# A change to a kernel

A Trainium2 kernel in Tile. Each change is traced through the code before it is run; then its result is given, and at the end why.

## The inputs

From the reference program:

~~~python
D_MODEL = 1024
BATCH = 1
SEQ = 512
DEPTH = 2
DEC_BATCH = 1
DEC_SEQ = 256
PAST_LEN = 128
N_MIXERS = 2
N_ATTN_LAYERS = (DEPTH + 1) // 2
N_CONV_LAYERS = DEPTH // 2
HEAD_DIM = 64
N_HEADS = D_MODEL // HEAD_DIM
N_KV_HEADS = N_HEADS // 4
Q_PER_KV = N_HEADS // N_KV_HEADS
WINDOW = 128
BLOCK = 128
N_BUCKETS = 32
MAX_DISTANCE = 128
CONV_WIDTH = 3
D_FF = 4 * D_MODEL
PLE_DIM = 256
EPS = 1e-6
NEG_INF = -1e30
kernel_name = "hybrid_swa_shortconv_encoder"
_drawn_inputs = setup_inputs
def setup_inputs(seed: int = 0) -> dict:
    key = jax.random.key(seed)
    ks = jax.random.split(key, 20)
    f32 = jnp.float32
    D = D_MODEL
    qkv_w = (N_HEADS + 2 * N_KV_HEADS) * HEAD_DIM
    def nrm(k, shape, scale):
        return jax.random.normal(k, shape, f32) * scale
    return {
        "x_prompt": nrm(ks[0], (BATCH, SEQ, D), 1.0),
        "x_sample": nrm(ks[1], (DEC_BATCH, DEC_SEQ, D), 1.0),
        "p_prompt": nrm(ks[2], (DEPTH, BATCH, SEQ, PLE_DIM), 1.0),
        "p_sample": nrm(ks[3], (DEPTH, DEC_BATCH, DEC_SEQ, PLE_DIM), 1.0),
        "rel_bias": nrm(ks[4], (N_BUCKETS, N_HEADS), 0.3),
        "attn_w_qkv": nrm(ks[5], (N_ATTN_LAYERS, D, qkv_w), D ** -0.5),
        "attn_w_o": nrm(ks[6], (N_ATTN_LAYERS, N_HEADS * HEAD_DIM, D), (N_HEADS * HEAD_DIM) ** -0.5),
        "attn_sink": nrm(ks[7], (N_ATTN_LAYERS, N_HEADS), 0.5),
        "conv_w_in": nrm(ks[8], (N_CONV_LAYERS, D, 3 * D), D ** -0.5),
        "conv_w": nrm(ks[9], (N_CONV_LAYERS, CONV_WIDTH, D), CONV_WIDTH ** -0.5),
        "conv_w_out": nrm(ks[10], (N_CONV_LAYERS, D, D), D ** -0.5),
        "mlp_w_up": nrm(ks[11], (DEPTH, D, D_FF), D ** -0.5),
        "mlp_w_down": nrm(ks[12], (DEPTH, D_FF, D), D_FF ** -0.5),
        "ple_w_gate": nrm(ks[13], (DEPTH, D, D), D ** -0.5),
        "ple_w_proj": nrm(ks[14], (DEPTH, PLE_DIM, D), PLE_DIM ** -0.5),
        "norm_mix": 1.0 + nrm(ks[15], (DEPTH, D), 0.05),
        "norm_mlp": 1.0 + nrm(ks[16], (DEPTH, D), 0.05),
        "norm_ple": 1.0 + nrm(ks[17], (DEPTH, D), 0.05),
        "final_norm": 1.0 + nrm(ks[18], (D,), 0.05),
    }
def setup_inputs(seed=0):
    import zlib
    import numpy as np
    out = dict(_drawn_inputs(seed))
    spreads = {}
    factors = {'attn_sink': 54.835, 'norm_ple': 6.243}
    for name, (base, spread) in spreads.items():
        noise = np.random.default_rng([zlib.crc32(name.encode()), seed]).standard_normal(out[name].shape)
        drawn = base * np.exp(spread * noise) if base else spread * noise
        out[name] = __import__('jax').numpy.asarray(drawn.astype(out[name].dtype))
    for name, factor in factors.items():
        out[name] = (out[name] * factor).astype(out[name].dtype)
    return out
~~~

## The kernel

This version passes the check below.

~~~python
from contextlib import ExitStack
import numpy as np
import concourse.bass as bass
import concourse.tile as tile
from concourse import mybir
from concourse._compat import with_exitstack
from concourse.masks import make_identity
F32 = mybir.dt.float32
F32R = mybir.dt.float32r
AF = mybir.ActivationFunctionType
ALU = mybir.AluOpType
AX = mybir.AxisListType
PSUM = bass.MemoryType.PSUM
DRAM = bass.MemoryType.DRAM
P = 128
D = 1024
KB = D // P
SEQS = (512, 256)
T = sum(SEQS)
HEADS, KV, HD = 16, 4, 64
REP = HEADS // KV
FF = 4096
PLE = 256
EPS = 1e-6
NEG = -1e30
CH = 1024
FG = 4
NG = FF // (FG * P)
SKEW = 511
@with_exitstack
def trunk_kernel(ctx: ExitStack, tc: tile.TileContext, a: dict, out: bass.AP):
    nc = tc.nc
    act, dve, pe = nc.scalar, nc.vector, nc.tensor
    const = ctx.enter_context(tc.tile_pool(name="const", bufs=1))
    main = ctx.enter_context(tc.tile_pool(name="main", bufs=1))
    slots = ctx.enter_context(tc.tile_pool(name="slots", bufs=2))
    wp = ctx.enter_context(tc.tile_pool(name="wp", bufs=2))
    stat = ctx.enter_context(tc.tile_pool(name="stat", bufs=1))
    tmp = ctx.enter_context(tc.tile_pool(name="tmp", bufs=3))
    dram = ctx.enter_context(tc.tile_pool(name="dram", bufs=1, space=DRAM))
    vec = const.tile([P, 7 * KB + 3 * KB], F32, name="vec")
    nc.scalar.dma_start(vec[:], a["vec"][:])
    def gain(i, m):
        return vec[:, i * KB + m : i * KB + m + 1]
    def tap(t, m):
        return vec[:, (7 + t) * KB + m : (7 + t) * KB + m + 1]
    sink = const.tile([P, HEADS], F32, name="sink")
    nc.scalar.dma_start(sink[:], a["sink"][:].broadcast_to([P, HEADS]))
    nsink = const.tile([P, HEADS], F32, name="nsink")
    dve.tensor_scalar(nsink[:], sink[:], -1.0, None, ALU.mult)
    ident = const.tile([P, P], F32, name="ident")
    make_identity(nc, ident[:])
    ones32 = const.tile([P, P], F32, name="ones32")
    dve.memset(ones32[:], 1.0)
    ones = const.tile([P, P], F32R, name="ones")
    dve.tensor_copy(ones[:], ones32[:])
    eps = const.tile([P, 1], F32, name="eps")
    dve.memset(eps[:], EPS)
    def split(hi, lo, src):
        act.activation(hi, src, AF.Copy)
        dve.tensor_tensor(lo, src, hi.bitcast(F32), ALU.subtract)
    def weight(src, shape, tag="", bufs=2):
        raw = wp.tile([P, CH], F32, name="wraw", bufs=3)
        nc.sync.dma_start(raw[:], src)
        hi = wp.tile([P, CH], F32R, tag="whi" + tag, name="whi", bufs=bufs)
        lo = wp.tile([P, CH], F32R, tag="wlo" + tag, name="wlo", bufs=bufs)
        split(hi[:], lo[:], raw[:])
        n0, n1 = shape
        return (
            hi[:].rearrange("p (k m) -> p k m", k=n0),
            lo[:].rearrange("p (k m) -> p k m", k=n0),
        )
    def group(ps, terms, start=True, stop=True):
        n = len(terms)
        for i, (wh, wl, xh, xl) in enumerate(terms):
            for j, (w, x) in enumerate(((wh, xh), (wh, xl), (wl, xh))):
                o = 0
                for s in SEQS:
                    pe.matmul(
                        ps[:, o : o + s],
                        lhsT=w,
                        rhs=x[:, o : o + s],
                        start=start and i == 0 and j == 0,
                        stop=stop and i == n - 1 and j == 2,
                    )
                    o += s
    def terms_of(w, xs, col=0):
        hi, lo = w
        return [
            (hi[:, k, col : col + P], lo[:, k, col : col + P], xs[:, 0, k, :], xs[:, 1, k, :])
            for k in range(hi.shape[1])
        ]
    class Norm:
        def __init__(self, i, name):
            self.i, self.name = i, name
            self.xs = slots.tile([P, 2, KB, T], F32R, tag="S", name=f"xs_{name}")
            self.acc = stat.tile([P, T], F32, tag="acc", name=f"acc_{name}")
        def block(self, m, xb):
            g = gain(self.i, m)
            hi, lo = self.xs[:, 0, m, :], self.xs[:, 1, m, :]
            act.activation(hi, xb, AF.Copy, scale=g)
            dve.scalar_tensor_tensor(lo, xb, g, hi.bitcast(F32), ALU.mult, ALU.subtract)
            self.square(m, xb)
        def square(self, m, xb):
            if m == 0:
                act.activation(self.acc[:], xb, AF.Square)
            else:
                sq = tmp.tile([P, T], F32, tag="t", name="sq")
                act.activation(sq[:], xb, AF.Square)
                dve.tensor_tensor(self.acc[:], self.acc[:], sq[:], ALU.add)
        def rstd(self, psum, tag="mm", bufs=None):
            ah = tmp.tile([P, T], F32R, tag="t", name="ah")
            al = tmp.tile([P, T], F32R, tag="t", name="al")
            split(ah[:], al[:], self.acc[:])
            ss = psum.tile([P, 1024], F32, tag=tag, name="ss", bufs=bufs)
            o = 0
            for s in SEQS:
                pe.matmul(ss[:, o : o + s], lhsT=ones[:], rhs=ah[:, o : o + s], start=True, stop=False)
                pe.matmul(ss[:, o : o + s], lhsT=ones[:], rhs=al[:, o : o + s], start=False, stop=True)
                o += s
            act.preload_act_table_set("natural_log_exp_and_others")
            v = tmp.tile([P, T], F32, tag="t", name="v")
            dve.tensor_scalar(v[:], ss[:, :T], 1.0 / D, EPS, ALU.mult, ALU.add)
            ln = tmp.tile([P, T], F32, tag="t", name="ln")
            act.activation(ln[:], ss[:, :T], AF.Ln, scale=1.0 / D, bias=eps[:])
            y = tmp.tile([P, T], F32, tag="t", name="y")
            act.activation(y[:], ln[:], AF.Exp, scale=-0.5)
            act.activation(ln[:], y[:], AF.Square)
            dve.scalar_tensor_tensor(v[:], ln[:], -0.5, v[:], ALU.mult, ALU.mult)
            r = stat.tile([P, T], F32, tag="rstd", name=f"rstd_{self.name}")
            dve.scalar_tensor_tensor(r[:], v[:], 1.5, y[:], ALU.add, ALU.mult)
            return r
    def mixer_attention():
        x = main.tile([P, KB, T], F32, tag="x", name="x_in")
        for m in range(KB):
            nc.sync.dma_start(x[:, m, :], a["x"][m])
        norm = Norm(0, "mix0")
        for m in range(KB):
            norm.block(m, x[:, m, :])
        xs = norm.xs
        with ExitStack() as s1:
            psum = s1.enter_context(tc.tile_pool(name="psA", bufs=2, space=PSUM))
            ap = s1.enter_context(tc.tile_pool(name="attn", bufs=2))
            rb = ap.tile([32, HEADS], F32, name="rb", bufs=1)
            nc.scalar.dma_start(rb[:], a["rel_bias"][:])
            oh = ap.tile([32, 512], F32, tag="L", name="oh", bufs=4)
            nc.scalar.dma_start(oh[:], a["onehot"][:])
            mk = ap.tile([HEADS, 512], F32, tag="L", name="mk", bufs=4)
            nc.scalar.dma_start(mk[:], a["mask"][:].broadcast_to([HEADS, 512]))
            bp = psum.tile([P, 512], F32, tag="O", name="bp", bufs=1)
            pe.matmul(bp[:HEADS, :], lhsT=rb[:], rhs=oh[:], start=True, stop=True)
            brow = ap.tile([HEADS, 512], F32, tag="L", name="brow", bufs=4)
            dve.tensor_tensor(brow[:], bp[:HEADS, :], mk[:], ALU.add)
            skew = dram.tile([HEADS, P * SKEW], F32, name="skew")
            nc.scalar.dma_start(
                skew[:].rearrange("h (i m) -> h i m", i=P),
                brow[:, None, :SKEW].broadcast_to([HEADS, P, SKEW]),
            )
            def project(w, xs):
                ps = psum.tile([P, 1024], F32, tag="mm", name="mm")
                group(ps, terms_of(w, xs))
                return ps
            att = slots.tile([P, 16, T], F32R, tag="S", name="att")
            khh, kll, qst = att[:, 0:4, :], att[:, 4:8, :], att[:, 8:16, :]
            kps = []
            for c in range(2):
                kps.append(project(weight(a["w_k"][c], (KB, P)), xs))
            r = norm.rstd(psum, "S", 1)
            rt = psum.tile([P, 1024], F32, tag="S", name="rt", bufs=1)
            for n in range(T // P):
                pe.transpose(rt[:, n * P : (n + 1) * P], r[:, n * P : (n + 1) * P], ident[:])
            rc = ap.tile([P, T // P], F32, name="rc", bufs=1)
            dve.tensor_copy(rc[:], rt[:, :T].rearrange("p (n t) -> p n t", n=T // P)[:, :, 0])
            for c in range(2):
                t = tmp.tile([P, T], F32, tag="t", name="kt")
                dve.tensor_tensor(t[:], kps[c][:, :T], r[:], ALU.mult)
                for j in range(2):
                    g = 2 * c + j
                    own, other = slice(64 * j, 64 * j + 64), slice(64 - 64 * j, 128 - 64 * j)
                    act.activation(khh[own, g, :], t[own, :], AF.Copy)
                    act.activation(khh[other, g, :], t[own, :], AF.Copy)
                    h = khh[own, g, :].bitcast(F32)
                    dve.tensor_tensor(kll[own, g, :], t[own, :], h, ALU.subtract)
                    dve.tensor_tensor(kll[other, g, :], t[own, :], h, ALU.subtract)
            vv = ap.tile([P, T // P, KV, 2, HD], F32R, name="vv", bufs=1)
            wv = [weight(a["w_v"][i], (4, 256)) for i in range(2)]
            for n in range(T // P):
                ps = psum.tile([P, 1024], F32, tag="mm", name="mm")
                for k in range(KB):
                    xh = xs[:, 0, k, n * P : (n + 1) * P]
                    xl = xs[:, 1, k, n * P : (n + 1) * P]
                    wh, wl = wv[k // 4][0][:, k % 4, :], wv[k // 4][1][:, k % 4, :]
                    pe.matmul(ps[:, :256], lhsT=xh, rhs=wh, start=k == 0, stop=False)
                    pe.matmul(ps[:, :256], lhsT=xh, rhs=wl, start=False, stop=False)
                    pe.matmul(ps[:, :256], lhsT=xl, rhs=wh, start=False, stop=k == KB - 1)
                src = ps[:, :256].rearrange("p (g d) -> p g d", g=KV)
                hi, lo = vv[:, n, :, 0, :], vv[:, n, :, 1, :]
                act.activation(hi, src, AF.Copy, scale=rc[:, n : n + 1])
                dve.scalar_tensor_tensor(lo, src, rc[:, n : n + 1], hi.bitcast(F32), ALU.mult, ALU.subtract)
            def queries(c):
                ps = project(weight(a["w_q"][c], (KB, P)), xs)
                t = tmp.tile([P, T], F32, tag="t", name="qt")
                dve.scalar_tensor_tensor(t[:], ps[:, :T], HD**-0.5, r[:], ALU.mult, ALU.mult)
                for j in range(2):
                    own, other = slice(64 * j, 64 * j + 64), slice(64 - 64 * j, 128 - 64 * j)
                    dst = qst[:, (2 * c + j) % 8, :]
                    act.activation(dst[own, :], t[own, :], AF.Copy)
                    dve.tensor_tensor(dst[other, :], t[own, :], dst[own, :].bitcast(F32), ALU.subtract)
            sfull = main.tile([P, KB, T], F32, tag="x", name="ao")
            def attend(g):
                bias = []
                for hp in range(2):
                    b = ap.tile([P, 2, 384], F32, name="bias", bufs=2)
                    h0 = REP * g + 2 * hp
                    win = skew[h0 : h0 + 2, P - 1 : P - 1 + P * (SKEW - 1)]
                    nc.scalar.dma_start(
                        b[:], win.rearrange("h (i m) -> i h m", i=P)[:, :, :384]
                    )
                    bias.append(b)
                lo_blk = 0
                for s in SEQS:
                    hi_blk = lo_blk + s // P
                    for n in range(lo_blk, hi_blk):
                        k0, k1 = max(n - 1, lo_blk), min(n + 1, hi_blk - 1)
                        nk = k1 - k0 + 1
                        w = nk * P
                        j0 = (k0 - n + 1) * P
                        mx = ap.tile([P, REP], F32, name="mx")
                        lg = []
                        for hp in range(2):
                            S = psum.tile([P, 2, 512], F32, tag="S", name="S", bufs=1)
                            for j in range(2):
                                q = qst[:, (REP * g + 2 * hp + j) % 8, n * P : (n + 1) * P]
                                pe.matmul(S[:, j, :w], lhsT=q, rhs=khh[:, g, k0 * P : k0 * P + w], start=True, stop=False)
                                pe.matmul(S[:, j, :w], lhsT=q, rhs=kll[:, g, k0 * P : k0 * P + w], start=False, stop=True)
                            L = ap.tile([P, 2, 384], F32, tag="L", name="L", bufs=4)
                            dve.tensor_tensor(L[:, :, :w], S[:, :, :w], bias[hp][:, :, j0 : j0 + w], ALU.add)
                            dve.tensor_reduce(mx[:, 2 * hp : 2 * hp + 2], L[:, :, :w], op=ALU.max, axis=AX.X)
                            lg.append(L)
                        hs = slice(REP * g, REP * g + REP)
                        nm = ap.tile([P, REP], F32, name="nm")
                        dve.scalar_tensor_tensor(nm[:], mx[:], -1.0, nsink[:, hs], ALU.mult, ALU.min)
                        es = ap.tile([P, REP], F32, name="es")
                        dve.tensor_tensor(es[:], sink[:, hs], nm[:], ALU.add)
                        act.activation(es[:], es[:], AF.Exp)
                        sm = ap.tile([P, REP], F32, name="sm")
                        for h in range(REP):
                            Lh = lg[h // 2][:, h % 2, :w]
                            act.activation(Lh, Lh, AF.Exp, bias=nm[:, h : h + 1], accum_out=sm[:, h : h + 1])
                        dve.tensor_tensor(sm[:], sm[:], es[:], ALU.add)
                        dve.reciprocal(sm[:], sm[:])
                        for h in range(REP):
                            Lh = lg[h // 2][:, h % 2, :w]
                            dve.tensor_scalar(Lh, Lh, sm[:, h : h + 1], None, ALU.mult)
                        O = psum.tile([P, 512], F32, tag="O", name="O", bufs=1)
                        for b in range(nk):
                            pt = psum.tile([P, 512], F32, tag="PT", name="pt", bufs=1)
                            for h in range(REP):
                                pe.transpose(
                                    pt[:, h * P : (h + 1) * P],
                                    lg[h // 2][:, h % 2, b * P : (b + 1) * P],
                                    ident[:],
                                )
                            ph = ap.tile([P, 512], F32R, name="ph", bufs=2)
                            pl = ap.tile([P, 512], F32R, name="pl", bufs=2)
                            act.activation(ph[:], pt[:], AF.Copy)
                            dve.tensor_tensor(pl[:], pt[:], ph[:].bitcast(F32), ALU.subtract)
                            v = vv[:, k0 + b, g, :, :].rearrange("p a d -> p (a d)")
                            pe.matmul(O[:], lhsT=v, rhs=ph[:], start=b == 0, stop=False)
                            pe.matmul(O[:], lhsT=v, rhs=pl[:], start=False, stop=b == nk - 1)
                        ot = ap.tile([64, 512], F32, name="ot", bufs=1)
                        act.activation(ot[:], O[64:128, :], AF.Copy)
                        for j in range(2):
                            dst = sfull[64 * j : 64 * j + 64, 2 * g : 2 * g + 2, n * P : (n + 1) * P]
                            top = O[0:64, :].rearrange("p (c j q) -> p c j q", c=2, j=2)[:, :, j, :]
                            bot = ot[:].rearrange("p (c j q) -> p c j q", c=2, j=2)[:, :, j, :]
                            dve.tensor_tensor(dst, top, bot, ALU.add)
                    lo_blk = hi_blk
            queries(0)
            queries(1)
            for g in range(KV):
                attend(g)
                if g + 1 < KV:
                    queries(2 * g + 2)
                    queries(2 * g + 3)
            aos = slots.tile([P, 2, KB, T], F32R, tag="S", name="aos")
            for m in range(KB):
                split(aos[:, 0, m, :], aos[:, 1, m, :], sfull[:, m, :])
        return aos
    aos = mixer_attention()
    psum = ctx.enter_context(tc.tile_pool(name="ps", bufs=4, space=PSUM))
    x = main.tile([P, KB, T], F32, tag="x", name="x")
    def fresh(name="mm"):
        return psum.tile([P, 1024], F32, tag="mm", name=name)
    def project_add(w, src, norm):
        for m in range(KB):
            ps = fresh()
            group(ps, terms_of(weight(w[m], (KB, P)), src))
            dve.tensor_tensor(x[:, m, :], x[:, m, :], ps[:, :T], ALU.add)
            norm.block(m, x[:, m, :])
    def mlp(l, norm, nxt):
        xs = norm.xs
        ga = slots.tile([P, 2, 2, FG, T], F32R, tag="S", name=f"act{l}")
        r = None
        for gi in range(NG + 1):
            if gi < NG:
                for f in range(FG):
                    ps = fresh()
                    group(ps, terms_of(weight(a["up"][l, gi * FG + f], (KB, P)), xs))
                    if r is None:
                        r = norm.rstd(psum)
                    t = tmp.tile([P, T], F32, tag="t", name="u")
                    dve.scalar_tensor_tensor(t[:], ps[:, :T], 0.0, r[:], ALU.max, ALU.mult)
                    act.activation(t[:], t[:], AF.Square)
                    split(ga[:, gi % 2, 0, f, :], ga[:, gi % 2, 1, f, :], t[:])
            if gi > 0:
                src = ga[:, (gi - 1) % 2]
                for j in range(KB // 2):
                    w = weight(a["down"][l, (gi - 1) * (KB // 2) + j], (FG, 256))
                    for i in range(2):
                        m = 2 * j + i
                        ps = fresh()
                        group(ps, terms_of(w, src, col=i * P))
                        dve.tensor_tensor(x[:, m, :], x[:, m, :], ps[:, :T], ALU.add)
                        if gi == NG:
                            nxt.block(m, x[:, m, :])
    def ple_inputs(l):
        pr = pp_pool.tile([P, 2, T], F32, tag="p", name="praw", bufs=1)
        nc.sync.dma_start(pr[:], a["p"][l])
        ps = pp_pool.tile([P, 2, 2, T], F32R, tag="ps", name="psplit", bufs=1)
        split(ps[:, 0], ps[:, 1], pr[:])
        return ps
    def ple(l, norm, nxt):
        ps = ple_inputs(l)
        r = None
        for m in range(KB):
            if m % 4 == 0:
                wpj = weight(a["proj"][l, m // 4], (2, 512))
            gp, pp = fresh("gate"), None
            group(gp, terms_of(weight(a["gate"][l, m], (KB, P)), norm.xs))
            if r is None:
                r = norm.rstd(psum)
            pp = fresh("proj")
            group(pp, terms_of(wpj, ps, col=(m % 4) * P))
            t = tmp.tile([P, T], F32, tag="t", name="gt")
            dve.tensor_tensor(t[:], gp[:, :T], r[:], ALU.mult)
            act.activation(t[:], t[:], AF.Sigmoid)
            dve.tensor_tensor(t[:], pp[:, :T], t[:], ALU.mult)
            dve.tensor_tensor(x[:, m, :], x[:, m, :], t[:], ALU.add)
            if hasattr(nxt, "xs"):
                nxt.block(m, x[:, m, :])
            else:
                nxt.square(m, x[:, m, :])
    def mixer_conv(norm, nxt):
        ys = slots.tile([P, 2, KB, T], F32R, tag="S", name="ys")
        r = None
        Z = T + 3
        with tc.tile_pool(name="cv", bufs=2) as cv:
            for m in range(KB):
                cp, up, bp = fresh("c"), None, None
                group(cp, terms_of(weight(a["w_in"][KB + m], (KB, P)), norm.xs))
                if r is None:
                    r = norm.rstd(psum)
                    r2 = cv.tile([P, T], F32, name="rstd2", bufs=1)
                    act.activation(r2[:], r[:], AF.Square)
                up = fresh("u")
                group(up, terms_of(weight(a["w_in"][2 * KB + m], (KB, P)), norm.xs))
                c = tmp.tile([P, T], F32, tag="t", name="c")
                dve.tensor_tensor(c[:], cp[:, :T], r2[:], ALU.mult)
                z = cv.tile([P, Z], F32, name="z")
                y = cv.tile([P, Z], F32, name="y")
                s0, s1 = SEQS
                for o in (0, s0 + 1, T + 2):
                    nc.gpsimd.memset(z[:, o : o + 1], 0.0)
                dve.tensor_tensor(z[:, 1 : 1 + s0], c[:, :s0], up[:, :s0], ALU.mult)
                dve.tensor_tensor(z[:, s0 + 2 : T + 2], c[:, s0:], up[:, s0:T], ALU.mult)
                n = T + 1
                dve.tensor_scalar(y[:, :n], z[:, 0:n], tap(0, m), None, ALU.mult)
                dve.scalar_tensor_tensor(y[:, :n], z[:, 1 : 1 + n], tap(1, m), y[:, :n], ALU.mult, ALU.add)
                dve.scalar_tensor_tensor(y[:, :n], z[:, 2 : 2 + n], tap(2, m), y[:, :n], ALU.mult, ALU.add)
                bp = fresh("b")
                group(bp, terms_of(weight(a["w_in"][m], (KB, P)), norm.xs))
                b = tmp.tile([P, T], F32, tag="t", name="b")
                dve.tensor_tensor(b[:], bp[:, :T], r[:], ALU.mult)
                dve.tensor_tensor(b[:, :s0], b[:, :s0], y[:, :s0], ALU.mult)
                dve.tensor_tensor(b[:, s0:], b[:, s0:], y[:, s0 + 1 : n], ALU.mult)
                split(ys[:, 0, m, :], ys[:, 1, m, :], b[:])
        project_add(a["w_out"], ys, nxt)
    class Last(Norm):
        def __init__(self):
            self.i, self.name = 6, "final"
            self.acc = stat.tile([P, T], F32, tag="acc", name="acc_final")
    pp_pool = ctx.enter_context(tc.tile_pool(name="pp", bufs=1))
    for m in range(KB):
        nc.sync.dma_start(x[:, m, :], a["x"][m])
    n1 = Norm(2, "mlp0")
    project_add(a["w_o"], aos, n1)
    n2 = Norm(4, "ple0")
    mlp(0, n1, n2)
    n3 = Norm(1, "mix1")
    ple(0, n2, n3)
    n4 = Norm(3, "mlp1")
    mixer_conv(n3, n4)
    n5 = Norm(5, "ple1")
    mlp(1, n4, n5)
    n6 = Last()
    ple(1, n5, n6)
    r = n6.rstd(psum)
    for m in range(KB):
        o = tmp.tile([P, T], F32, tag="t", name="o")
        dve.scalar_tensor_tensor(o[:], x[:, m, :], gain(6, m), r[:], ALU.mult, ALU.mult)
        nc.sync.dma_start(out[m], o[:])
def _t5_onehot():
    steps = np.array([1, 2, 3, 4, 5, 6, 7, 8, 12, 16, 23, 32, 46, 64, 91])
    rel = np.arange(512) - 255
    n = np.abs(rel)
    bucket = np.where(rel > 0, 16, 0) + (n[:, None] >= steps[None, :]).sum(1)
    inside = n <= 128
    onehot = np.zeros((32, 512), np.float32)
    onehot[bucket[inside], np.nonzero(inside)[0]] = 1.0
    mask = np.where(inside, 0.0, NEG).astype(np.float32)[None, :]
    return onehot, mask
def _layout(i):
    c = np.ascontiguousarray
    f = {k: np.asarray(v) for k, v in i.items()}
    def cols(w):
        k, m = w.shape
        return c(w.reshape(k // P, P, m // P, P).transpose(2, 1, 0, 3).reshape(m // P, P, k))
    def rows(w, n, step):
        k, m = w.shape
        g = k // (n * P)
        return c(
            w.reshape(g, n, P, m // step, step).transpose(0, 3, 2, 1, 4).reshape(g * (m // step), P, n * step)
        )
    qkv = f["attn_w_qkv"][0]
    x = np.concatenate([f["x_prompt"][0].T, f["x_sample"][0].T], 1)
    p = [
        np.concatenate([f["p_prompt"][l, 0].T, f["p_sample"][l, 0].T], 1).reshape(2, P, T).transpose(1, 0, 2)
        for l in range(2)
    ]
    vecs = [*f["norm_mix"], *f["norm_mlp"], *f["norm_ple"], f["final_norm"], *f["conv_w"][0]]
    onehot, mask = _t5_onehot()
    return {
        "x": c(x.reshape(KB, P, T)),
        "p": c(np.stack(p)),
        "vec": c(np.concatenate([v.reshape(KB, P).T for v in vecs], 1)),
        "sink": c(f["attn_sink"]),
        "rel_bias": c(f["rel_bias"]),
        "onehot": onehot,
        "mask": mask,
        "w_q": cols(qkv[:, : HEADS * HD]),
        "w_k": cols(qkv[:, HEADS * HD : (HEADS + KV) * HD]),
        "w_v": rows(qkv[:, (HEADS + KV) * HD :], 4, 256),
        "w_o": cols(f["attn_w_o"][0]),
        "w_in": cols(f["conv_w_in"][0]),
        "w_out": cols(f["conv_w_out"][0]),
        "up": c(np.stack([cols(w) for w in f["mlp_w_up"]])),
        "down": c(np.stack([rows(w, FG, 256) for w in f["mlp_w_down"]])),
        "gate": c(np.stack([cols(w) for w in f["ple_w_gate"]])),
        "proj": c(np.stack([rows(w, 2, 512) for w in f["ple_w_proj"]])),
    }
def kernel(**inputs):
    import concourse.bacc as _bacc
    from concourse.bass_utils import run_bass_kernel_spmd as _run
    nc = _bacc.Bacc("TRN2", target_bir_lowering=False, num_devices=1)
    arrays, args = {}, {}
    for name, v in _layout(inputs).items():
        arrays[f"in_{name}"] = v
        args[name] = nc.dram_tensor(f"in_{name}", v.shape, mybir.dt.from_np(v.dtype), kind="ExternalInput").ap()
    out = nc.dram_tensor("out", (KB, P, T), F32, kind="ExternalOutput").ap()
    with tile.TileContext(nc) as tc:
        trunk_kernel(tc, args, out)
    r = _run(nc, [arrays], core_ids=[0])
    y = r.results[0]["out"].reshape(D, T)
    s0 = SEQS[0]
    return np.ascontiguousarray(y[:, :s0].T)[None], np.ascontiguousarray(y[:, s0:].T)[None]
~~~

## The check

Each version is built for the chip and then run in the instruction-level simulator with its race detector on. The run must end, and the outputs must be finite and agree with the reference within bounds. A version can fail by a data race, a semaphore race, a deadlock, NaN or inf, wrong values, a read of memory that it has not written, or a refusal by the build. The simulator fills memory that was never written with NaN and refuses most reads of bytes that still belong to an earlier tile. Tile gives a tile its slot at its first write; tiles of one tag take their slots in the order in which the code first writes them, while other ready work may be reordered; a deadlock over slots is found when the kernel is built.

## Change 1, to the kernel above

~~~diff
--- before.py
+++ after.py
@@ -24,9 +24,11 @@
 EPS = 1e-6
 NEG = -1e30
 CH = 1024
+BM, BS, BO, BT, BL = 1, 2, 2, 2, 4
 FG = 4
 NG = FF // (FG * P)
 SKEW = 511
+BACC = dict(dynamic_dma_scratch_size=1024)
 @with_exitstack
 def trunk_kernel(ctx: ExitStack, tc: tile.TileContext, a: dict, out: bass.AP):
     nc = tc.nc
@@ -46,8 +48,6 @@
         return vec[:, (7 + t) * KB + m : (7 + t) * KB + m + 1]
     sink = const.tile([P, HEADS], F32, name="sink")
     nc.scalar.dma_start(sink[:], a["sink"][:].broadcast_to([P, HEADS]))
-    nsink = const.tile([P, HEADS], F32, name="nsink")
-    dve.tensor_scalar(nsink[:], sink[:], -1.0, None, ALU.mult)
     ident = const.tile([P, P], F32, name="ident")
     make_identity(nc, ident[:])
     ones32 = const.tile([P, P], F32, name="ones32")
@@ -70,20 +70,19 @@
             hi[:].rearrange("p (k m) -> p k m", k=n0),
             lo[:].rearrange("p (k m) -> p k m", k=n0),
         )
-    def group(ps, terms, start=True, stop=True):
+    def group(ps, terms, tokens=T):
         n = len(terms)
         for i, (wh, wl, xh, xl) in enumerate(terms):
             for j, (w, x) in enumerate(((wh, xh), (wh, xl), (wl, xh))):
-                o = 0
-                for s in SEQS:
+                for o in range(0, tokens, 512):
+                    e = min(o + 512, tokens)
                     pe.matmul(
-                        ps[:, o : o + s],
+                        ps[:, o:e],
                         lhsT=w,
-                        rhs=x[:, o : o + s],
-                        start=start and i == 0 and j == 0,
-                        stop=stop and i == n - 1 and j == 2,
+                        rhs=x[:, o:e],
+                        start=i == 0 and j == 0,
+                        stop=i == n - 1 and j == 2,
                     )
-                    o += s
     def terms_of(w, xs, col=0):
         hi, lo = w
         return [
@@ -91,6 +90,8 @@
             for k in range(hi.shape[1])
         ]
     class Norm:
+        n = T
+        rtag = "rstd"
         def __init__(self, i, name):
             self.i, self.name = i, name
             self.xs = slots.tile([P, 2, KB, T], F32R, tag="S", name=f"xs_{name}")
@@ -106,50 +107,72 @@
                 act.activation(self.acc[:], xb, AF.Square)
             else:
                 sq = tmp.tile([P, T], F32, tag="t", name="sq")
-                act.activation(sq[:], xb, AF.Square)
-                dve.tensor_tensor(self.acc[:], self.acc[:], sq[:], ALU.add)
+                act.activation(sq[:, : self.n], xb, AF.Square)
+                dve.tensor_tensor(self.acc[:], self.acc[:], sq[:, : self.n], ALU.add)
         def rstd(self, psum, tag="mm", bufs=None):
-            ah = tmp.tile([P, T], F32R, tag="t", name="ah")
-            al = tmp.tile([P, T], F32R, tag="t", name="al")
-            split(ah[:], al[:], self.acc[:])
+            n = self.n
+            def fp(name, dt=F32):
+                return tmp.tile([P, T], dt, tag="t", name=name)[:, :n]
+            ah, al = fp("ah", F32R), fp("al", F32R)
+            split(ah, al, self.acc[:])
             ss = psum.tile([P, 1024], F32, tag=tag, name="ss", bufs=bufs)
-            o = 0
-            for s in SEQS:
-                pe.matmul(ss[:, o : o + s], lhsT=ones[:], rhs=ah[:, o : o + s], start=True, stop=False)
-                pe.matmul(ss[:, o : o + s], lhsT=ones[:], rhs=al[:, o : o + s], start=False, stop=True)
-                o += s
+            for o in range(0, n, 512):
+                e = min(o + 512, n)
+                pe.matmul(ss[:, o:e], lhsT=ones[:], rhs=ah[:, o:e], start=True, stop=False)
+                pe.matmul(ss[:, o:e], lhsT=ones[:], rhs=al[:, o:e], start=False, stop=True)
             act.preload_act_table_set("natural_log_exp_and_others")
-            v = tmp.tile([P, T], F32, tag="t", name="v")
-            dve.tensor_scalar(v[:], ss[:, :T], 1.0 / D, EPS, ALU.mult, ALU.add)
-            ln = tmp.tile([P, T], F32, tag="t", name="ln")
-            act.activation(ln[:], ss[:, :T], AF.Ln, scale=1.0 / D, bias=eps[:])
-            y = tmp.tile([P, T], F32, tag="t", name="y")
-            act.activation(y[:], ln[:], AF.Exp, scale=-0.5)
-            act.activation(ln[:], y[:], AF.Square)
-            dve.scalar_tensor_tensor(v[:], ln[:], -0.5, v[:], ALU.mult, ALU.mult)
-            r = stat.tile([P, T], F32, tag="rstd", name=f"rstd_{self.name}")
-            dve.scalar_tensor_tensor(r[:], v[:], 1.5, y[:], ALU.add, ALU.mult)
+            v, ln, y = fp("v"), fp("ln"), fp("y")
+            dve.tensor_scalar(v, ss[:, :n], 1.0 / D, EPS, ALU.mult, ALU.add)
+            act.activation(ln, ss[:, :n], AF.Ln, scale=1.0 / D, bias=eps[:])
+            act.activation(y, ln, AF.Exp, scale=-0.5)
+            act.activation(ln, y, AF.Square)
+            dve.scalar_tensor_tensor(v, ln, -0.5, v, ALU.mult, ALU.mult)
+            r = stat.tile([P, n], F32, tag=self.rtag, name=f"rstd_{self.name}")
+            dve.scalar_tensor_tensor(r[:], v, 1.5, y, ALU.add, ALU.mult)
             return r
+    pj = [dram.tile([KB, P, T], F32, name=f"pj{l}") for l in range(2)]
+    def load_inputs(l):
+        halves = []
+        for k in range(2):
+            t = tmp.tile([P, T], F32, tag="t", name="p")
+            nc.sync.dma_start(t[:], a["p"][l, :, k, :])
+            halves.append(t)
+        ps = main.tile([P, 2, 2, T], F32R, tag="p", name=f"p{l}")
+        for k in range(2):
+            split(ps[:, 0, k, :], ps[:, 1, k, :], halves[k][:])
+        return ps
+    def project_inputs(l, ps, w, q, psum):
+        for i in range(4):
+            o = psum.tile([P, 1024], F32, tag="mm", name="pj")
+            group(o, terms_of(w, ps, col=i * P))
+            t = tmp.tile([P, T], F32, tag="t", name="pjs")
+            act.activation(t[:], o[:, :T], AF.Copy)
+            nc.sync.dma_start(pj[l][4 * q + i], t[:])
     def mixer_attention():
+        s1 = ExitStack()
+        psum = s1.enter_context(tc.tile_pool(name="psA", bufs=BM, space=PSUM))
+        wpj = weight(a["proj"][0, 0], (2, 512))
+        p0 = load_inputs(0)
         x = main.tile([P, KB, T], F32, tag="x", name="x_in")
+        wk = [weight(a["w_k"][0], (KB, P))]
         for m in range(KB):
             nc.sync.dma_start(x[:, m, :], a["x"][m])
+        project_inputs(0, p0, wpj, 0, psum)
         norm = Norm(0, "mix0")
         for m in range(KB):
             norm.block(m, x[:, m, :])
         xs = norm.xs
-        with ExitStack() as s1:
-            psum = s1.enter_context(tc.tile_pool(name="psA", bufs=2, space=PSUM))
+        with s1:
             ap = s1.enter_context(tc.tile_pool(name="attn", bufs=2))
             rb = ap.tile([32, HEADS], F32, name="rb", bufs=1)
             nc.scalar.dma_start(rb[:], a["rel_bias"][:])
-            oh = ap.tile([32, 512], F32, tag="L", name="oh", bufs=4)
+            oh = ap.tile([32, 512], F32, tag="L", name="oh", bufs=BL)
             nc.scalar.dma_start(oh[:], a["onehot"][:])
-            mk = ap.tile([HEADS, 512], F32, tag="L", name="mk", bufs=4)
+            mk = ap.tile([HEADS, 512], F32, tag="L", name="mk", bufs=BL)
             nc.scalar.dma_start(mk[:], a["mask"][:].broadcast_to([HEADS, 512]))
-            bp = psum.tile([P, 512], F32, tag="O", name="bp", bufs=1)
+            bp = psum.tile([P, 512], F32, tag="O", name="bp", bufs=BO)
             pe.matmul(bp[:HEADS, :], lhsT=rb[:], rhs=oh[:], start=True, stop=True)
-            brow = ap.tile([HEADS, 512], F32, tag="L", name="brow", bufs=4)
+            brow = ap.tile([HEADS, 512], F32, tag="L", name="brow", bufs=BL)
             dve.tensor_tensor(brow[:], bp[:HEADS, :], mk[:], ALU.add)
             skew = dram.tile([HEADS, P * SKEW], F32, name="skew")
             nc.scalar.dma_start(
@@ -164,13 +187,15 @@
             khh, kll, qst = att[:, 0:4, :], att[:, 4:8, :], att[:, 8:16, :]
             kps = []
             for c in range(2):
-                kps.append(project(weight(a["w_k"][c], (KB, P)), xs))
-            r = norm.rstd(psum, "S", 1)
-            rt = psum.tile([P, 1024], F32, tag="S", name="rt", bufs=1)
+                if c:
+                    wk.append(weight(a["w_k"][c], (KB, P)))
+                kps.append(project(wk[c], xs))
+            r = norm.rstd(psum)
+            rc = ap.tile([P, T // P], F32, name="rc", bufs=1)
             for n in range(T // P):
-                pe.transpose(rt[:, n * P : (n + 1) * P], r[:, n * P : (n + 1) * P], ident[:])
-            rc = ap.tile([P, T // P], F32, name="rc", bufs=1)
-            dve.tensor_copy(rc[:], rt[:, :T].rearrange("p (n t) -> p n t", n=T // P)[:, :, 0])
+                rt = psum.tile([P, 512], F32, tag="S", name="rt", bufs=BS)
+                pe.transpose(rt[:, :P], r[:, n * P : (n + 1) * P], ident[:])
+                dve.tensor_copy(rc[:, n : n + 1], rt[:, 0:1])
             for c in range(2):
                 t = tmp.tile([P, T], F32, tag="t", name="kt")
                 dve.tensor_tensor(t[:], kps[c][:, :T], r[:], ALU.mult)
@@ -182,10 +207,11 @@
                     h = khh[own, g, :].bitcast(F32)
                     dve.tensor_tensor(kll[own, g, :], t[own, :], h, ALU.subtract)
                     dve.tensor_tensor(kll[other, g, :], t[own, :], h, ALU.subtract)
+            project_inputs(0, p0, weight(a["proj"][0, 1], (2, 512)), 1, psum)
             vv = ap.tile([P, T // P, KV, 2, HD], F32R, name="vv", bufs=1)
             wv = [weight(a["w_v"][i], (4, 256)) for i in range(2)]
             for n in range(T // P):
-                ps = psum.tile([P, 1024], F32, tag="mm", name="mm")
+                ps = psum.tile([P, 512], F32, tag="S", name="vp", bufs=BS)
                 for k in range(KB):
                     xh = xs[:, 0, k, n * P : (n + 1) * P]
                     xl = xs[:, 1, k, n * P : (n + 1) * P]
@@ -228,20 +254,29 @@
                         mx = ap.tile([P, REP], F32, name="mx")
                         lg = []
                         for hp in range(2):
-                            S = psum.tile([P, 2, 512], F32, tag="S", name="S", bufs=1)
+                            L = ap.tile([P, 2, 384], F32, tag="L", name="L", bufs=BL)
                             for j in range(2):
-                                q = qst[:, (REP * g + 2 * hp + j) % 8, n * P : (n + 1) * P]
-                                pe.matmul(S[:, j, :w], lhsT=q, rhs=khh[:, g, k0 * P : k0 * P + w], start=True, stop=False)
-                                pe.matmul(S[:, j, :w], lhsT=q, rhs=kll[:, g, k0 * P : k0 * P + w], start=False, stop=True)
-                            L = ap.tile([P, 2, 384], F32, tag="L", name="L", bufs=4)
-                            dve.tensor_tensor(L[:, :, :w], S[:, :, :w], bias[hp][:, :, j0 : j0 + w], ALU.add)
-                            dve.tensor_reduce(mx[:, 2 * hp : 2 * hp + 2], L[:, :, :w], op=ALU.max, axis=AX.X)
+                                h = REP * g + 2 * hp + j
+                                S = psum.tile([P, 512], F32, tag="S", name="S", bufs=BS)
+                                q = qst[:, h % 8, n * P : (n + 1) * P]
+                                pe.matmul(S[:, :w], lhsT=q, rhs=khh[:, g, k0 * P : k0 * P + w], start=True, stop=False)
+                                pe.matmul(S[:, :w], lhsT=q, rhs=kll[:, g, k0 * P : k0 * P + w], start=False, stop=True)
+                                dve.tensor_tensor_reduce(
+                                    L[:, j, :w],
+                                    S[:, :w],
+                                    bias[hp][:, j, j0 : j0 + w],
+                                    1.0,
+                                    sink[:, h : h + 1],
+                                    ALU.add,
+                                    ALU.max,
+                                    accum_out=mx[:, 2 * hp + j : 2 * hp + j + 1],
+                                )
                             lg.append(L)
                         hs = slice(REP * g, REP * g + REP)
                         nm = ap.tile([P, REP], F32, name="nm")
-                        dve.scalar_tensor_tensor(nm[:], mx[:], -1.0, nsink[:, hs], ALU.mult, ALU.min)
+                        dve.tensor_scalar(nm[:], mx[:], -1.0, None, ALU.mult)
                         es = ap.tile([P, REP], F32, name="es")
-                        dve.tensor_tensor(es[:], sink[:, hs], nm[:], ALU.add)
+                        dve.tensor_tensor(es[:], sink[:, hs], mx[:], ALU.subtract)
                         act.activation(es[:], es[:], AF.Exp)
                         sm = ap.tile([P, REP], F32, name="sm")
                         for h in range(REP):
@@ -252,9 +287,9 @@
                         for h in range(REP):
                             Lh = lg[h // 2][:, h % 2, :w]
                             dve.tensor_scalar(Lh, Lh, sm[:, h : h + 1], None, ALU.mult)
-                        O = psum.tile([P, 512], F32, tag="O", name="O", bufs=1)
+                        O = psum.tile([P, 512], F32, tag="O", name="O", bufs=BO)
                         for b in range(nk):
-                            pt = psum.tile([P, 512], F32, tag="PT", name="pt", bufs=1)
+                            pt = psum.tile([P, 512], F32, tag="PT", name="pt", bufs=BT)
                             for h in range(REP):
                                 pe.transpose(
                                     pt[:, h * P : (h + 1) * P],
@@ -283,12 +318,16 @@
                 if g + 1 < KV:
                     queries(2 * g + 2)
                     queries(2 * g + 3)
+            p1 = load_inputs(1)
+            for q in range(2):
+                project_inputs(1, p1, weight(a["proj"][1, q], (2, 512)), q, psum)
             aos = slots.tile([P, 2, KB, T], F32R, tag="S", name="aos")
             for m in range(KB):
                 split(aos[:, 0, m, :], aos[:, 1, m, :], sfull[:, m, :])
         return aos
     aos = mixer_attention()
     psum = ctx.enter_context(tc.tile_pool(name="ps", bufs=4, space=PSUM))
+    late = ctx.enter_context(tc.tile_pool(name="late", bufs=1))
     x = main.tile([P, KB, T], F32, tag="x", name="x")
     def fresh(name="mm"):
         return psum.tile([P, 1024], F32, tag="mm", name=name)
@@ -324,33 +363,52 @@
                         dve.tensor_tensor(x[:, m, :], x[:, m, :], ps[:, :T], ALU.add)
                         if gi == NG:
                             nxt.block(m, x[:, m, :])
-    def ple_inputs(l):
-        pr = pp_pool.tile([P, 2, T], F32, tag="p", name="praw", bufs=1)
-        nc.sync.dma_start(pr[:], a["p"][l])
-        ps = pp_pool.tile([P, 2, 2, T], F32R, tag="ps", name="psplit", bufs=1)
-        split(ps[:, 0], ps[:, 1], pr[:])
-        return ps
-    def ple(l, norm, nxt):
-        ps = ple_inputs(l)
+    def gate_block(l, m, w, xs, r, o, n, nxt):
+        gp = fresh("gate")
+        group(gp, terms_of(w, xs[:, :, :, o : o + n]), n)
+        if r is None:
+            r = nxt.prev.rstd(psum)
+        pr = late.tile([P, T], F32, tag="pj", name="pr", bufs=3)
+        nc.sync.dma_start(pr[:, :n], pj[l][m, :, o : o + n])
+        t = tmp.tile([P, T], F32, tag="t", name="gt")
+        dve.tensor_tensor(t[:, :n], gp[:, :n], r[:, o : o + n], ALU.mult)
+        act.activation(t[:, :n], t[:, :n], AF.Sigmoid)
+        dve.tensor_tensor(t[:, :n], pr[:, :n], t[:, :n], ALU.mult)
+        xb = x[:, m, o : o + n]
+        dve.tensor_tensor(xb, xb, t[:, :n], ALU.add)
+        return r
+    def ple(norm, nxt):
         r = None
+        nxt.prev = norm
         for m in range(KB):
-            if m % 4 == 0:
-                wpj = weight(a["proj"][l, m // 4], (2, 512))
-            gp, pp = fresh("gate"), None
-            group(gp, terms_of(weight(a["gate"][l, m], (KB, P)), norm.xs))
-            if r is None:
-                r = norm.rstd(psum)
-            pp = fresh("proj")
-            group(pp, terms_of(wpj, ps, col=(m % 4) * P))
-            t = tmp.tile([P, T], F32, tag="t", name="gt")
-            dve.tensor_tensor(t[:], gp[:, :T], r[:], ALU.mult)
-            act.activation(t[:], t[:], AF.Sigmoid)
-            dve.tensor_tensor(t[:], pp[:, :T], t[:], ALU.mult)
-            dve.tensor_tensor(x[:, m, :], x[:, m, :], t[:], ALU.add)
-            if hasattr(nxt, "xs"):
-                nxt.block(m, x[:, m, :])
+            r = gate_block(0, m, weight(a["gate"][0, m], (KB, P)), norm.xs, r, 0, T, nxt)
+            nxt.block(m, x[:, m, :])
+    def last_ple(norm):
+        r = None
+        held = slots.tile([P, 2, KB - 2, CH], F32R, tag="S", name="gw")
+        ws = []
+        for m in range(KB):
+            if m < 2:
+                w = weight(a["gate"][1, m], (KB, P))
             else:
-                nxt.square(m, x[:, m, :])
+                raw = wp.tile([P, CH], F32, name="wraw", bufs=3)
+                nc.sync.dma_start(raw[:], a["gate"][1, m])
+                split(held[:, 0, m - 2, :], held[:, 1, m - 2, :], raw[:])
+                w = tuple(held[:, i, m - 2, :].rearrange("p (k m) -> p k m", k=KB) for i in range(2))
+            ws.append(w)
+        o = 0
+        for s in SEQS:
+            fin = Last(o, s)
+            fin.prev = norm
+            for m in range(KB):
+                r = gate_block(1, m, ws[m], norm.xs, r, o, s, fin)
+                fin.square(m, x[:, m, o : o + s])
+            rf = fin.rstd(psum)
+            for m in range(KB):
+                y = tmp.tile([P, T], F32, tag="t", name="o")
+                dve.scalar_tensor_tensor(y[:, :s], x[:, m, o : o + s], gain(6, m), rf[:], ALU.mult, ALU.mult)
+                nc.sync.dma_start(out[m, :, o : o + s], y[:, :s])
+            o += s
     def mixer_conv(norm, nxt):
         ys = slots.tile([P, 2, KB, T], F32R, tag="S", name="ys")
         r = None
@@ -387,10 +445,9 @@
                 split(ys[:, 0, m, :], ys[:, 1, m, :], b[:])
         project_add(a["w_out"], ys, nxt)
     class Last(Norm):
-        def __init__(self):
-            self.i, self.name = 6, "final"
-            self.acc = stat.tile([P, T], F32, tag="acc", name="acc_final")
-    pp_pool = ctx.enter_context(tc.tile_pool(name="pp", bufs=1))
+        def __init__(self, o, n):
+            self.i, self.name, self.n, self.rtag = 6, f"final{o}", n, f"rstd{o}"
+            self.acc = stat.tile([P, n], F32, tag="acc", name=f"acc_final{o}")
     for m in range(KB):
         nc.sync.dma_start(x[:, m, :], a["x"][m])
     n1 = Norm(2, "mlp0")
@@ -398,18 +455,12 @@
     n2 = Norm(4, "ple0")
     mlp(0, n1, n2)
     n3 = Norm(1, "mix1")
-    ple(0, n2, n3)
+    ple(n2, n3)
     n4 = Norm(3, "mlp1")
     mixer_conv(n3, n4)
     n5 = Norm(5, "ple1")
     mlp(1, n4, n5)
-    n6 = Last()
-    ple(1, n5, n6)
-    r = n6.rstd(psum)
-    for m in range(KB):
-        o = tmp.tile([P, T], F32, tag="t", name="o")
-        dve.scalar_tensor_tensor(o[:], x[:, m, :], gain(6, m), r[:], ALU.mult, ALU.mult)
-        nc.sync.dma_start(out[m], o[:])
+    last_ple(n5)
 def _t5_onehot():
     steps = np.array([1, 2, 3, 4, 5, 6, 7, 8, 12, 16, 23, 32, 46, 64, 91])
     rel = np.arange(512) - 255
@@ -462,7 +513,7 @@
 def kernel(**inputs):
     import concourse.bacc as _bacc
     from concourse.bass_utils import run_bass_kernel_spmd as _run
-    nc = _bacc.Bacc("TRN2", target_bir_lowering=False, num_devices=1)
+    nc = _bacc.Bacc("TRN2", target_bir_lowering=False, num_devices=1, **BACC)
     arrays, args = {}, {}
     for name, v in _layout(inputs).items():
         arrays[f"in_{name}"] = v
~~~

### Trace

1. Hunks in order.
   - Constants: `BM, BS, BO, BT, BL = 1, 2, 2, 2, 4`, and `BACC` with a 1024-byte DMA scratch.
   - `nsink` removed.
   - `group`: takes `tokens` and steps by 512.
   - `Norm`: gains `n` and `rtag`. `rstd` slices its temporaries to `n`.
   - New DRAM tiles `pj0`, `pj1`, with `load_inputs` (main tag "p") and `project_inputs` (PSUM tag "mm").
   - `mixer_attention`: `psA` opens early with `bufs=BM`, and `ss` moves from tag "S" to tag "mm". `rt` and `vp` become single-bank tiles of tag "S".
   - `attend`: one-bank S tiles, a fused `tensor_tensor_reduce`, `es` from `mx`, two slots each for O and PT.
   - p1 projection at the end of attention.
   - New pool `late`; `gate_block`, `ple` and `last_ple` with `held` in slots; `Last(o, n)` per sequence.

2. `group`. With tokens=768 the ranges are 0:512 and 512:768, the same as SEQS gave. With tokens=256 there is one range, 0:256, and with 512 also one. `start` is true only at i=0, j=0. Each range begins on a bank boundary (512 fp32 is one 2 KiB bank), so one range's start does not clear the other's bits. The `ps[:, o:e]` line settles this.

3. PSUM space in `psA`. "mm" is [P,1024] F32, two banks, times BM=1: 2. "S" is 512 wide times 2: 2. "O": 2. "PT": 2. The total is 8 banks, exactly what exists. The later pool "ps" takes 4 x 2 = 8 after `with s1` ends. Space is no fault, but it leaves only one "mm" slot where the passing code had two.

4. SBUF space, in bytes per partition.
   - const: 320+64+512+512+512+32 = 1952.
   - main: x 24576 + p 12288 = 36864.
   - slots: 2 x 49152 = 98304. `gw` is 2x6x1024x4 = 49152, so there is no growth.
   - wp: 3x4096 + 2x4096 + 2x4096 = 28672.
   - stat: acc 3072, rstd 3072, rstd0 2048, rstd512 1024 = 9216.
   - tmp: 3 x 3072 = 9216.
   - Subtotal: 184224.
   - attn: rb 64, L 12288, rc 32, vv 12288, bias 6144, four small tags 256, ph and pl 8192, ot 2048 = 41312.
   - Total: 225536.

   The Trainium skill's SBUF page gives 224 KiB active, 229376, less the descriptor scratch. If the argument sets that to 1024, 228352 remain and 2816 are spare. Any scratch inside `make_identity` is not shown. In the later phase, late 9216 and cv about 15.5 KB give about 209 KB. The sum fits on the printed facts.

5. Start of attention, tag "mm" with one slot. `project_inputs(0, p0, wpj, 0, psum)` makes four `pj` tiles. Each is filled by `group`, copied by `act.activation(t[:], o[:, :T], AF.Copy)`, then free. The first trip writes the slot, the second waits for the copy of the first, and the fourth does likewise. None of these copies needs anything later. The weights are wpj, then wk[0], in two whi/wlo slots. wk[1] needs wpj's slot, which is free once the fourth `pj` group has run. No block arises here.

6. The K projections. The loop runs `kps.append(project(wk[c], xs))` for c=0 and c=1, and `project` makes `psum.tile([P, 1024], F32, tag="mm", name="mm")` with the pool's bufs, 1. Can kps[0] be released before kps[1] is first written? The accessors of kps[0] are its matmuls and one reader: `dve.tensor_tensor(t[:], kps[c][:, :T], r[:], ALU.mult)` in the later loop at c=0. That reader also takes `r`.

7. What `r` needs: `r = norm.rstd(psum)`. The defaults are now `tag="mm", bufs=None`, so `ss` is the third tile of this sequence in tag "mm". `r` comes from `v` and `y`, both computed from `ss[:, :n]`, and `ss` is first written by a matmul into that tile. So:
   - kps[0] holds the only slot until its reader runs;
   - the reader waits for `r`;
   - `r` waits for `ss`;
   - `ss` needs the slot, after kps[1];
   - kps[1] needs the slot that kps[0] holds.

   The cycle is closed.

8. Could another order escape? Suppose ready work is reordered so that `ss` is written early. First writes within one tag follow code order, so `ss` cannot pass kps[0] or kps[1]. Even with two slots, kps[0] and kps[1] would fill both and `ss` would still wait on a reader that needs `r`. In the old code `ss` was placed by `norm.rstd(psum, "S", 1)` in its own tag, and "mm" had two slots for the two K results. Both conditions are gone. No schedule breaks the cycle.

9. Fused reduce. `tensor_tensor_reduce(L, S, bias, 1.0, sink, ALU.add, ALU.max, accum_out=mx)`: one input in PSUM, one in SBUF, and a [P,1] fp32 pointer scalar. Only one tensor comes from PSUM, which the Trainium skill's PSUM page permits. If the scalar seeds the max, mx = max(sink, logits), nm = -mx and es = exp(sink - mx), equal to the old values. The builder's signature is not printed. Masked -1e30 entries go to exp 0.

10. Attention tags. L has four slots; each block writes two, and `oh`, `mk`, `brow` are used up earlier. The S tiles have no reader beyond the reduce. For `rt`, the transpose writes 128 columns and column 0 is read. For `vp`, 256 columns are written and 256 read. No reader of the S, `rt` or `vp` tiles depends on a later tile of its own tag.

11. `rstd` temporaries. ah and al go first; v, ln and y are first written after the matmuls can free them. Three slots hold v, ln and y as before. In `load_inputs` two halves of tag "t" are live, with no third needed. Main tag "p": p1 waits for p0, whose last use is the `project_inputs` call with q=1.

12. PLE tail. `pj[l]` rows 4q+i, q=0,1, i=0..3, cover 0..7, all written before `gate_block` reads them through tracked DRAM tiles. `held` takes the slot of mlp1's `ga` while n5.xs keeps the other. ws[0] and ws[1] occupy both whi/wlo slots and nobody asks for a third. acc_final0 follows n5.acc, which is read by `rstd` at m=0 before the first `square`. `r` (tag rstd) survives the second sequence because the Last tiles use rstd0 and rstd512. Output slices 0:512 and 512:768 cover all tokens.

13. Weighing. Everything outside the K section closes on the printed lines, apart from the unprinted signature and a space total that fits narrowly. The one certain fault is the "mm" slot cycle of steps 6 to 8, which holds on every schedule. The forecast is that the build reports a deadlock over slots before any instruction is simulated.

Verdict before the run: it deadlocks (chance of passing: 3 in 100).

### Result

The version deadlocked.

~~~text
DeadlockException: Deadlock detected!
Tile bias_1296 (needed by I-1297, InstDMACopy from kernel.py::242) is waiting for a slot of tag 'bias' (without tag= or offset=, a tile's tag is its name) of pool 'attn' (bufs=2); all of that tag's slots are held by bias_776, bias_778.
Tile mm_300 (needed by I-301, InstMatmult from kernel.py::79) is waiting for a slot of tag 'mm' (without tag= or offset=, a tile's tag is its name) of pool 'psA' (bufs=1); all of that tag's slots are held by mm_245.
Tile whi_481 (needed by I-483, InstActivation from kernel.py::60) is waiting for a slot of tag 'whi' (without tag= or offset=, a tile's tag is its name) of pool 'wp' (bufs=2); all of that tag's slots are held by whi_296, whi_410.
Tile wraw_715 (needed by I-716, InstDMACopy from kernel.py::64) is waiting for a slot of tag 'wraw' (without tag= or offset=, a tile's tag is its name) of pool 'wp' (bufs=3); all of that tag's slots are held by wraw_479, wraw_485, wraw_654.
If the tiles on a line above must be live at the same time, raise bufs= for their tag or give some of them another tag.
  line 522, in kernel: with tile.TileContext(nc) as tc:
~~~

## Trying a fix

Steps 6 to 8 found this: mm_300 is kps[1], and mm_245, which holds the only "mm" slot of pool psA, is kps[0]. A repair must let each K result be read before the next "mm" tile is written; computing `r` first keeps the eight-bank layout.

~~~diff
--- before.py
+++ after.py
@@ -186,9 +186,4 @@
             att = slots.tile([P, 16, T], F32R, tag="S", name="att")
             khh, kll, qst = att[:, 0:4, :], att[:, 4:8, :], att[:, 8:16, :]
-            kps = []
-            for c in range(2):
-                if c:
-                    wk.append(weight(a["w_k"][c], (KB, P)))
-                kps.append(project(wk[c], xs))
             r = norm.rstd(psum)
             rc = ap.tile([P, T // P], F32, name="rc", bufs=1)
@@ -199,5 +194,7 @@
             for c in range(2):
                 t = tmp.tile([P, T], F32, tag="t", name="kt")
-                dve.tensor_tensor(t[:], kps[c][:, :T], r[:], ALU.mult)
+                if c:
+                    wk.append(weight(a["w_k"][c], (KB, P)))
+                dve.tensor_tensor(t[:], project(wk[c], xs)[:, :T], r[:], ALU.mult)
                 for j in range(2):
                     g = 2 * c + j
~~~

`ss` now takes the "mm" slot and leaves it after `v` and `ln`; each K result is then multiplied by the finished `r` before the next is written. No tile or byte is added. The "t" and weight tags keep closed lifetimes. The remaining risk is what the deadlock hid: the meaning of `tensor_tensor_reduce`, whose call did get through tracing. A pass is likelier than not. Chance of passing: 85 in 100.

The patched version passed the check.

The run confirms the cure (the patched version was not run on a chip); it does not test the hunks of change 1 singly. "A repair must let each K result be read before the next "mm" tile is written" is too strong: two "mm" slots with `ss` in tag "S", as before the change, would also break the cycle, in four banks for "mm", two for "S" and one each for "O" and "PT". Three "mm" slots would break it too, but they take six of the eight banks, and the tags "S", "O" and "PT" need at least one each, so with the tiles and tags as they stand they do not fit in the one pool `psA`. The patch gives up issuing the K matmuls ahead of the `rstd` chain.

## Why change 1 failed

The deciding rule comes from the code's lifetimes and the message: a tag needs as many slots as it has tiles that must be live together, and a tile stays live until its last reader, whose other operands may need tiles of the same tag.

Before the change, the `bufs=2` of `psA` held both K results, and `norm.rstd(psum, "S", 1)` put `ss` in tag "S", outside "mm".

On a chip. The build stops while the instructions are being ordered, so no program exists and nothing reaches a chip.

The trace in hindsight. Steps 6 to 8 decided it and hold. Step 8's remark that two slots would still block also holds: with the K results projected first, the count is three. Its words "in its own tag" are loose: the old `ss` shared tag "S" with `rt` and the logits tiles. What mattered is that no K result was in that tag. The totals of step 4, 184224, 41312 and 225536 with 2816 spare, recount the same.

Step 4 rested on `BACC` setting the scratch size and on the unprinted scratch of `make_identity`; step 9 rested on the unprinted signature of `tensor_tensor_reduce`. The failing run tells nothing of the values. The patched version keeps `BACC` and the fused reduce and passes, so the build accepts both and the outputs stay within bounds. The trace named no second fault, and none showed once the first was gone.

To carry over. When a change lowers a tag's `bufs` or moves a tile into a tag, count the tiles of that tag that must be written before the first one's last reader can run, including any tile of the same tag which that reader's other operand needs.
